# A change to a kernel

A Trainium2 kernel in Tile. Each change is traced through the code before it is run; then its result is given, and at the end why.

## The inputs

From the reference program:

~~~python
D_MODEL = 2048
BATCH = 1
SEQ = 256
DEPTH = 1
HEAD_DIM = 128
N_HEADS_MOBA = 8
N_HEADS_SB = 8
D_MOBA = N_HEADS_MOBA * HEAD_DIM
D_SB = N_HEADS_SB * HEAD_DIM
D_MIX = D_MOBA + D_SB
D_QKV = 3 * D_MIX
D_FF = 4 * D_MODEL
MOBA_BLOCK = 256
MOBA_TOPK = 3
MOBA_Q_CHUNK = 16
SB_Q_BLOCK = 128
ROPE_THETA = 500000.0
ROPE_DIMS = HEAD_DIM // 4
EPS = 1e-6
NEG = -1e30
kernel_name = "hymba_moba_stickbreaking_sqrelu_block"
_drawn_inputs = setup_inputs
def setup_inputs(seed: int = 0) -> dict:
    key = jax.random.key(seed)
    ks = jax.random.split(key, 12)
    f32 = jnp.float32
    x = jax.random.normal(ks[0], (BATCH, SEQ, D_MODEL), f32)
    mix_norm_g = 1.0 + 0.02 * jax.random.normal(ks[1], (DEPTH, D_MODEL), f32)
    w_in = jax.random.normal(ks[2], (DEPTH, D_MODEL, D_QKV), f32) * D_MODEL ** -0.5
    moba_out_g = 1.0 + 0.02 * jax.random.normal(ks[3], (DEPTH, D_MOBA), f32)
    sb_out_g = 1.0 + 0.02 * jax.random.normal(ks[4], (DEPTH, D_SB), f32)
    w_out = jax.random.normal(ks[5], (DEPTH, D_MIX, D_MODEL), f32) * D_MIX ** -0.5
    mlp_norm_g = 1.0 + 0.02 * jax.random.normal(ks[6], (DEPTH, D_MODEL), f32)
    w_up = jax.random.normal(ks[7], (DEPTH, D_MODEL, D_FF), f32) * D_MODEL ** -0.5
    w_down = jax.random.normal(ks[8], (DEPTH, D_FF, D_MODEL), f32) * D_FF ** -0.5
    final_norm_g = 1.0 + 0.02 * jax.random.normal(ks[9], (D_MODEL,), f32)
    return {"x": x, "mix_norm_g": mix_norm_g, "w_in": w_in, "moba_out_g": moba_out_g,
            "sb_out_g": sb_out_g, "w_out": w_out, "mlp_norm_g": mlp_norm_g,
            "w_up": w_up, "w_down": w_down, "final_norm_g": final_norm_g}
def setup_inputs(seed=0):
    import zlib
    import numpy as np
    out = dict(_drawn_inputs(seed))
    spreads = {}
    factors = {'moba_out_g': 5.659, 'sb_out_g': 5.394, 'mlp_norm_g': 3.699, 'final_norm_g': 2.786}
    for name, (base, spread) in spreads.items():
        noise = np.random.default_rng([zlib.crc32(name.encode()), seed]).standard_normal(out[name].shape)
        drawn = base * np.exp(spread * noise) if base else spread * noise
        out[name] = __import__('jax').numpy.asarray(drawn.astype(out[name].dtype))
    for name, factor in factors.items():
        out[name] = (out[name] * factor).astype(out[name].dtype)
    return out
~~~

## The kernel

This version passes the check below.

~~~python
from contextlib import ExitStack
import numpy as np
import concourse.bass as bass
import concourse.tile as tile
from concourse import mybir
from concourse._compat import with_exitstack
F32 = mybir.dt.float32
F32R = mybir.dt.float32r
AF = mybir.ActivationFunctionType
ALU = mybir.AluOpType
AX = mybir.AxisListType
P = 128
S = 256
D = 2048
DH = 128
NH = 8
DG = NH * DH
DQKV = 6 * DG
DFF = 4 * D
HALF = 16
THETA = 500000.0
EPS = 1e-6
NEG = -1e30
SCALE = DH ** -0.5
KI = 4
WARM0, WARM1 = 12, 6
CW = 512
def shape_constants():
    inv = (THETA ** (-np.arange(HALF, dtype=np.float32) / HALF)).astype(np.float32)
    ang = np.arange(S, dtype=np.float32)[None, :] * inv[:, None]
    c, s = np.cos(ang, dtype=np.float32), np.sin(ang, dtype=np.float32)
    out = np.zeros((P, 2 * S + 3 * P), np.float32)
    out[:2 * HALF, :S] = np.concatenate([c, c])
    out[:2 * HALF, S:2 * S] = np.concatenate([-s, s])
    diag = np.where(np.arange(P)[None, :] <= np.arange(P)[:, None], 0.0, NEG)
    out[:, 2 * S:2 * S + P] = diag
    out[:, 2 * S + 2 * P:] = diag
    return out
@with_exitstack
def layer(ctx: ExitStack, tc, x, mix_g, w_in, moba_g, sb_g, w_out, mlp_g, w_up, w_down, fin_g,
          consts, out):
    nc = tc.nc
    pool = lambda name, bufs=1, **k: ctx.enter_context(tc.tile_pool(name=name, bufs=bufs, **k))
    cp = pool("cp")
    rawp = pool("rawp", 3)
    hlp = pool("hlp", 3)
    acc = pool("acc", 6, space=bass.MemoryType.PSUM)
    att = pool("att", 2, space=bass.MemoryType.PSUM)
    ctx.enter_context(tc.manual_schedule())
    xs = cp.tile([P, 2, D], F32, name="xs")
    xv = x.rearrange("(t p) d -> p t d", p=P)
    grow = cp.tile([2 * HALF, P], F32, name="grow")
    gmix = cp.tile([HALF, P], F32, name="gmix")
    cst = cp.tile([P, 2 * S + 3 * P], F32, name="cst")
    cosr, sinr, dmask = cst[:32, :S], cst[:32, S:2 * S], cst[:, 2 * S:]
    def load_x(c):
        nc.sync.dma_start(xs[:, :, c * CW:(c + 1) * CW], xv[:, :, c * CW:(c + 1) * CW])
    ident = cp.tile([P, P], F32, name="ident")
    onesw = cp.tile([P, S], F32, name="onesw")
    nc.gpsimd.memset(onesw, 1.0)
    ones = onesw[:, :P]
    nc.gpsimd.affine_select(out=ident, in_=ones, pattern=[[-1, P]], compare_op=ALU.is_equal,
                            fill=0.0, base=0, channel_multiplier=1)
    mhalf = cp.tile([P, 2], F32, name="mhalf")
    nc.gpsimd.memset(mhalf, -0.5)
    items = []
    for h in range(2):
        for kind in ("q", "v", "k"):
            base = 3 * DG + {"q": 0, "k": 1, "v": 2}[kind] * DG + h * CW
            items += [("b" + kind, h, j, w_in, j * KI * P, base) for j in range(4)]
    for h in range(2):
        for kind in ("q", "v", "k"):
            base = {"q": 0, "k": 1, "v": 2}[kind] * DG + h * CW
            items += [("a" + kind, h, j, w_in, j * KI * P, base) for j in range(4)]
    for g in (1, 0):
        for c in (0, 2):
            items += [("o", (g, n), j, w_out, g * DG + j * KI * P, n * CW) for j in range(2) for n in (c, c + 1)]
    for hf in range(2):
        for c in range(8):
            items += [("u", (hf, c), j, w_up, j * KI * P, hf * 4096 + c * CW) for j in range(4)]
        for c in range(4):
            items += [("d", (hf, c), j, w_down, hf * 4096 + j * KI * P, c * CW) for j in range(8)]
    raws, parts = {}, {}
    def fetch(i):
        if i >= len(items):
            return
        _, _, _, w, k0, c0 = items[i]
        raw = rawp.tile([P, KI, CW], F32, name="raw")
        raws[i] = raw
        src = w[k0:k0 + KI * P, c0:c0 + CW].rearrange("(k p) c -> p k c", p=P)
        step = 1 if i == 0 else KI
        for k in range(0, KI, step):
            nc.sync.dma_start(raw[:, k:k + step], src[:, k:k + step])
    def split_hi(i, ks=slice(0, KI)):
        if i >= len(items):
            return
        if i not in parts:
            parts[i] = (hlp.tile([P, KI, CW], F32R, name="wh"), hlp.tile([P, KI, CW], F32R, name="wl"))
        nc.scalar.activation(parts[i][0][:, ks], raws[i][:, ks], AF.Copy)
    def split_lo(i, ks=slice(0, KI)):
        if i >= len(items):
            return
        wh, wl = parts[i]
        nc.vector.tensor_sub(wl[:, ks], raws[i][:, ks], wh[:, ks].bitcast(F32))
    def split_k(i, k, n=1):
        split_hi(i, slice(k, k + n))
        split_lo(i, slice(k, k + n))
    def rms_scale(r, ss, n):
        nc.vector.tensor_scalar(r, ss, 1.0 / n, EPS, op0=ALU.mult, op1=ALU.add)
        nc.gpsimd.tensor_tensor(r, r, mhalf[:, :r.shape[-1]], op=ALU.pow)
    junk = cp.tile([P, CW], F32, name="junk")
    g48 = cp.tile([P, 48], F32, name="g48")
    actT = cp.tile([P, 16, 2 * S], F32R, name="actT")
    def to_columns(src, gcol, kts, between=None):
        ps = [att.tile([P, 512], F32, name="att") for _ in range(2)]
        for n, k in enumerate(kts):
            for t in range(2):
                c = n // 2 * S + t * P
                nc.tensor.transpose(ps[n % 2][:, c:c + P], src[:, t, k * P:(k + 1) * P], ident)
        for n, k in enumerate(kts):
            g = g48[:, gcol + k:gcol + k + 1]
            src_ps = ps[n % 2][:, n // 2 * S:(n // 2 + 1) * S]
            hi, lo = actT[:, k, 0:S], actT[:, k, S:2 * S]
            nc.scalar.activation(hi, src_ps, AF.Copy, scale=g)
            nc.vector.scalar_tensor_tensor(lo, src_ps, g, hi.bitcast(F32), op0=ALU.mult, op1=ALU.subtract)
            if between:
                between(n)
    load_x(0)
    nc.scalar.dma_start(gmix, mix_g.rearrange("(k p) -> k p", p=P))
    for i in range(3):
        fetch(i)
        load_x(i + 1)
    ss1 = cp.tile([P, 2, 4], F32, name="ss1")
    r1 = cp.tile([P, 2], F32, name="r1")
    r1b = cp.tile([P, S], F32, name="r1b")
    def x_piece(c, n):
        def between(k):
            if k % 2:
                for j in range(k - 1, k + 1, n):
                    split_k(c, j, n)
        to_columns(xs, 0, list(range(4 * c, 4 * c + 4)), between)
    def x_square(c):
        for t in range(2):
            nc.scalar.activation(junk, xs[:, t, c * CW:(c + 1) * CW], AF.Square, accum_out=ss1[:, t, c:c + 1])
    def x_scale():
        nc.vector.tensor_reduce(r1, ss1, axis=AX.X, op=ALU.add)
        rms_scale(r1, r1, D)
        for t in range(2):
            nc.vector.tensor_scalar(junk[:, t * P:(t + 1) * P], ident, r1[:, t:t + 1], None, op0=ALU.mult)
    def x_spread():
        ps = att.tile([P, 512], F32, name="att")
        for t in range(2):
            nc.tensor.matmul(ps[:, t * P:(t + 1) * P], ones, junk[:, t * P:(t + 1) * P], start=True, stop=True)
        nc.scalar.copy(r1b, ps[:, :S])
    idle = acc.tile([P, 512], F32, name="acc")
    def warm(n):
        for _ in range(n):
            nc.tensor.transpose(idle[:, :P], ident, ident)
    nc.scalar.copy(junk[:, :1], mhalf[:, :1])
    warm(WARM0)
    gps = att.tile([P, 512], F32, name="att")
    nc.tensor.transpose(gps[:, :16], gmix, ident[:16, :16])
    nc.vector.tensor_copy(g48[:, :16], gps[:, :16])
    x_piece(0, 1)
    warm(WARM1)
    def small_operands():
        nc.scalar.dma_start(grow[0:16], mlp_g.rearrange("(k p) -> k p", p=P))
        nc.scalar.dma_start(grow[16:24], moba_g.rearrange("(k p) -> k p", p=P))
        nc.scalar.dma_start(grow[24:32], sb_g.rearrange("(k p) -> k p", p=P))
        nc.scalar.dma_start(cst, consts)
    def gains():
        ps = att.tile([P, 512], F32, name="att")
        nc.tensor.transpose(ps[:, :32], grow, ident[:32, :32])
        nc.vector.tensor_copy(g48[:, 16:48], ps[:, :32])
    def w_stationary(i, ps, j, nj, done):
        wh, wl = parts.pop(i)
        mk = [(m, k) for m in range(4) for k in range(KI)]
        if i < 3:
            mk = [(m, k) for k in range(KI) for m in range(4)]
        for n, (m, k) in enumerate(mk):
            kt = j * KI + k
            first, last = j == 0 and k == 0, j == nj - 1 and k == KI - 1
            nc.tensor.matmul(ps[m], wh[:, k, m * P:(m + 1) * P], actT[:, kt, :], start=first, stop=False)
            nc.tensor.matmul(ps[m][:, S:2 * S], wl[:, k, m * P:(m + 1) * P], actT[:, kt, 0:S],
                             start=False, stop=last)
            if last:
                done(m)
            if n == (3 if i < 3 else 7):
                yield
    def x_part(i, ps, j, nj, xT, k0, t, done):
        wh, wl = parts[i]
        for k in range(KI):
            kt = k0 + j * KI + k
            first, last = j == 0 and k == 0, j == nj - 1 and k == KI - 1
            hi, lo = xT[:, kt, t * P:(t + 1) * P], xT[:, kt, S + t * P:S + (t + 1) * P]
            nc.tensor.matmul(ps[t], hi, wh[:, k, :], start=first, stop=False)
            nc.tensor.matmul(ps[t], hi, wl[:, k, :], start=False, stop=False)
            nc.tensor.matmul(ps[t], lo, wh[:, k, :], start=False, stop=last)
        if last:
            done(t)
    def x_stationary(i, ps, j, nj, xT, k0, done):
        for t in range(2):
            x_part(i, ps, j, nj, xT, k0, t, done)
            if t == 0:
                yield
        parts.pop(i)
    LOOK = 2
    hooks = {}
    def at(slot, f, *a):
        hooks.setdefault(slot, []).append((f, a))
    def run_hooks(slot):
        for f, a in hooks.pop(slot, []):
            f(*a)
    state = {"i": 0}
    def step(work):
        i = state["i"]
        state["i"] += 1
        fetch(i + 3)
        h0, h1 = slice(0, KI // 2), slice(KI // 2, KI)
        ahead = i + LOOK if i >= LOOK else len(items)
        if i > LOOK:
            split_hi(ahead, h0)
        for _ in work(i):
            run_hooks(2 * i)
            split_hi(ahead, h1 if i > LOOK else slice(0, KI))
            split_lo(ahead, h0)
        run_hooks(2 * i + 1)
        split_lo(ahead, h1)
        del raws[i]
    for c in range(3):
        at(2 * c, x_piece, c + 1, 2)
    at(5, small_operands)
    for c in range(4):
        at((4, 5, 7, 9)[c], x_square, c)
    at(10, gains)
    at(10, x_scale)
    at(12, x_spread)
    with ExitStack() as phase:
        qkvp = phase.enter_context(tc.tile_pool(name="qkvp", bufs=2))
        aw = phase.enter_context(tc.tile_pool(name="aw", bufs=2))
        op = phase.enter_context(tc.tile_pool(name="op", bufs=1))
        oT = op.tile([P, 16, 2 * S], F32R, name="oT")
        osq = op.tile([P, S], F32, name="osq")
        rg = op.tile([P, 2, 2], F32, name="rg")
        def qk_out(dst, ps, m):
            low = aw.tile([P, S], F32, name="low")
            nc.scalar.copy(low, ps[:, S:2 * S])
            nc.vector.tensor_add(dst[:, m, :], ps[:, 0:S], low)
        def qk_scale(dst, m, rope):
            if rope:
                rot = aw.tile([32, 2, S], F32, name="rot", bufs=1)
                nc.vector.stream_shuffle(rot[:, 0], dst[:32, m, :], [(r + HALF) % 32 for r in range(32)])
                nc.vector.tensor_mul(rot[:, 0], rot[:, 0], sinr)
                nc.vector.tensor_mul(rot[:, 1], dst[:32, m, :], cosr)
                nc.vector.tensor_add(dst[:32, m, :], rot[:, 0], rot[:, 1])
            nc.gpsimd.tensor_mul(dst[:, m, :], dst[:, m, :], r1b)
        def scores(qT, kT, m):
            ps = att.tile([P, 512], F32, name="att")
            nc.tensor.matmul(ps[:, 0:P], qT[:, m, 0:P], kT[:, m, 0:P], start=True, stop=True)
            nc.tensor.matmul(ps[:, P:3 * P], qT[:, m, P:S], kT[:, m, :], start=True, stop=True)
            return ps
        def probs_sb(qT, kT, m, box):
            ps = scores(qT, kT, m)
            a = aw.tile([P, 3 * P], F32, name="prob", bufs=4)
            s = aw.tile([P, 3 * P], F32, name="stay")
            c = aw.tile([P, 3 * P], F32, name="cum")
            nc.scalar.activation(a, ps[:, :3 * P], AF.Sigmoid, scale=SCALE)
            nc.scalar.activation(s, ps[:, :3 * P], AF.Sigmoid, scale=-SCALE)
            for b in (0, 2):
                blk = slice(b * P, (b + 1) * P)
                nc.gpsimd.affine_select(out=a[:, blk], in_=a[:, blk], pattern=[[-1, P]], compare_op=ALU.is_gt,
                                        fill=0.0, base=0, channel_multiplier=1)
                nc.gpsimd.affine_select(out=s[:, blk], in_=s[:, blk], pattern=[[-1, P]], compare_op=ALU.is_gt,
                                        fill=1.0, base=0, channel_multiplier=1)
            for lo, hi in ((0, P), (P, 3 * P)):
                nc.vector.tensor_tensor_scan(c[:, lo:hi][:, ::-1], s[:, lo:hi][:, ::-1], onesw[:, :hi - lo], 1.0,
                                             op0=ALU.mult, op1=ALU.mult)
            n = 3 * P - 1
            nc.vector.tensor_mul(a[:, :n], a[:, :n], c[:, 1:])
            box[m] = a
        def probs_moba(qT, kT, m, box):
            ps = scores(qT, kT, m)
            a = aw.tile([P, 3 * P], F32, name="prob", bufs=4)
            st = aw.tile([P, 4], F32, name="st")
            nc.vector.scalar_tensor_tensor(a, ps[:, :3 * P], SCALE, dmask, op0=ALU.mult, op1=ALU.add)
            for t, (lo, hi) in enumerate(((0, P), (P, 3 * P))):
                nc.vector.tensor_reduce(st[:, t:t + 1], a[:, lo:hi], axis=AX.X, op=ALU.max, negate=True)
                nc.scalar.activation(a[:, lo:hi], a[:, lo:hi], AF.Exp, bias=st[:, t:t + 1],
                                     accum_out=st[:, 2 + t:3 + t])
            nc.vector.reciprocal(st[:, 2:4], st[:, 2:4])
            for t, (lo, hi) in enumerate(((0, P), (P, 3 * P))):
                nc.vector.tensor_scalar(a[:, lo:hi], a[:, lo:hi], st[:, 2 + t:3 + t], None, op0=ALU.mult)
            box[m] = a
        def turn(m, box, tbox):
            a = box.pop(m)
            ps = att.tile([P, 512], F32, name="att")
            for b in range(3):
                nc.tensor.transpose(ps[:, b * P:(b + 1) * P], a[:, b * P:(b + 1) * P], ident)
            aT = aw.tile([P, 3 * P], F32, name="aT")
            nc.scalar.copy(aT, ps[:, :3 * P])
            tbox[m] = aT
        def values(g, h, m, vs, tbox):
            aT = tbox.pop(m)
            e = g * NH + h * 4 + m
            col = slice(m * P, (m + 1) * P)
            ps = att.tile([P, 512], F32, name="att")
            nc.tensor.matmul(ps[:, :S], vs[:, 0, col], aT[:, :S], start=True, stop=False)
            nc.tensor.matmul(ps[:, P:S], vs[:, 1, col], aT[:, S:3 * P], start=False, stop=True)
            gain = g48[:, 32 + e:33 + e]
            hi, lo = oT[:, e, 0:S], oT[:, e, S:2 * S]
            fresh = h == 0 and m == 0
            sq = osq if fresh else aw.tile([P, S], F32, name="sq")
            nc.scalar.activation(hi, ps[:, :S], AF.Copy, scale=gain)
            nc.scalar.activation(sq, ps[:, :S], AF.Square)
            nc.vector.scalar_tensor_tensor(lo, ps[:, :S], gain, hi.bitcast(F32), op0=ALU.mult, op1=ALU.subtract)
            if not fresh:
                nc.gpsimd.tensor_add(osq, osq, sq)
        def group_scale(g):
            ps = att.tile([P, 512], F32, name="att")
            for t in range(2):
                nc.tensor.matmul(ps[:, t:t + 1], osq[:, t * P:(t + 1) * P], ones[:, 0:1], start=True, stop=True)
            nc.vector.tensor_copy(rg[:, g, :], ps[:, 0:2])
            rms_scale(rg[:, g, :], rg[:, g, :], DG)
        for gi, (g, h) in enumerate(((1, 0), (1, 1), (0, 0), (0, 1))):
            rope = g == 0
            gap, d1, d2 = (3, 4, 5) if gi == 3 else (4, 5, 7)
            qT = qkvp.tile([P, 4, S], F32, name="qT")
            kT = qkvp.tile([P, 4, S], F32, name="kT")
            vs = qkvp.tile([P, 2, CW], F32, name="vs")
            def v_out(t):
                if t == 0:
                    nc.scalar.activation(vs[:, 0, :], ps[0], AF.Copy, scale=r1[:, 0:1])
                else:
                    nc.vector.tensor_scalar(vs[:, 1, :], ps[1], r1[:, 1:2], None, op0=ALU.mult)
            def head_out(kind, m):
                dst = qT if kind == "q" else kT
                qk_out(dst, ps[m], m)
                if kind == "q":
                    at(2 * state["i"] + (6 if gi == 0 else 0) + 2 * m, qk_scale, dst, m, rope)
                elif m == 0:
                    qk_scale(dst, m, rope)
                else:
                    at(2 * state["i"] + gap * m - 1, qk_scale, dst, m, rope)
            for kind in "qvk":
                ps = [acc.tile([P, 512], F32, name="acc") for _ in range(2 if kind == "v" else 4)]
                for j in range(4):
                    if kind == "v":
                        step(lambda i: x_stationary(i, ps, j, 4, actT, 0, v_out))
                    else:
                        step(lambda i: w_stationary(i, ps, j, 4, lambda m: head_out(kind, m)))
            box, tbox = {}, {}
            i0 = 2 * state["i"]
            probs = probs_moba if g == 0 else probs_sb
            for m in range(4):
                at(i0 + 2 + gap * m, probs, qT, kT, m, box)
                at(i0 + 2 + gap * m + d1, turn, m, box, tbox)
                at(i0 + 2 + gap * m + d2, values, g, h, m, vs, tbox)
            if h == 1:
                at(i0 + 2 + gap * 3 + d2 + 2, group_scale, g)
        ssx = op.tile([P, 2, 4], F32, name="ssx")
        def o_out(g, c, ps, t):
            cs = slice(c * CW, (c + 1) * CW)
            nc.vector.scalar_tensor_tensor(xs[:, t, cs], ps[t], rg[:, g, t:t + 1], xs[:, t, cs],
                                           op0=ALU.mult, op1=ALU.add)
            if g == 0:
                nc.scalar.activation(junk[:, :CW], xs[:, t, cs], AF.Square, accum_out=ssx[:, t, c:c + 1])
        for g in (1, 0):
            for c in (0, 2):
                ps = [[acc.tile([P, 512], F32, name="acc") for _ in range(2)] for _ in range(2)]
                for j in range(2):
                    for n in range(2):
                        step(lambda i: x_stationary(i, ps[n], j, 2, oT, g * NH,
                                                    lambda t: o_out(g, c + n, ps[n], t)))
                        if g == 0 and j == 1:
                            at(2 * state["i"], to_columns, xs, 16, list(range(4 * (c + n), 4 * (c + n) + 4)))
        r2 = cp.tile([P, 2], F32, name="r2")
        nc.vector.tensor_reduce(r2, ssx, axis=AX.X, op=ALU.add)
        nc.vector.tensor_scalar(r2, r2, 1.0 / D, EPS, op0=ALU.mult, op1=ALU.add)
        nc.vector.reciprocal(r2, r2)
    mp = pool("mp")
    mw = pool("mw", 3)
    fgb = mp.tile([P, D], F32, name="fgb")
    def load_fgb():
        nc.scalar.dma_start(fgb, fin_g.rearrange("(o d) -> o d", o=1).to_broadcast([P, D]))
    at(2 * state["i"] + 16, load_fgb)
    uT = mp.tile([P, 32, 2 * S], F32R, name="uT")
    ssf = mp.tile([P, 2, 4], F32, name="ssf")
    rf = mp.tile([P, 2], F32, name="rf")
    def up_out(ps, f):
        low = mw.tile([P, S], F32, name="ulow")
        u = mw.tile([P, S], F32, name="u")
        hi, lo = uT[:, f, 0:S], uT[:, f, S:2 * S]
        nc.scalar.copy(low, ps[:, S:2 * S])
        nc.vector.tensor_add(u, ps[:, 0:S], low)
        nc.vector.scalar_tensor_tensor(u, u, 0.0, u, op0=ALU.max, op1=ALU.mult)
        nc.scalar.activation(hi, u, AF.Copy)
        nc.gpsimd.tensor_sub(lo, u, hi.bitcast(F32))
    def d_out(hf, c, ps, t):
        cs = slice(c * CW, (c + 1) * CW)
        nc.vector.scalar_tensor_tensor(xs[:, t, cs], ps[t], r2[:, t:t + 1], xs[:, t, cs],
                                       op0=ALU.mult, op1=ALU.add)
        if hf == 1:
            nc.scalar.activation(junk[:, :CW], xs[:, t, cs], AF.Square, accum_out=ssf[:, t, c:c + 1])
            if c < 3:
                nc.vector.tensor_mul(xs[:, t, cs], xs[:, t, cs], fgb[:, cs])
            if c == 2:
                nc.vector.tensor_reduce(rf[:, t:t + 1], ssf[:, t, :3], axis=AX.X, op=ALU.add)
                nc.vector.tensor_scalar(rf[:, t:t + 1], rf[:, t:t + 1], 1.0 / D, EPS, op0=ALU.mult, op1=ALU.add)
            if c == 3:
                finish(t)
    def finish(t):
        r = rf[:, t:t + 1]
        nc.vector.scalar_tensor_tensor(r, ssf[:, t, 3:4], 1.0 / D, r, op0=ALU.mult, op1=ALU.add)
        nc.gpsimd.tensor_tensor(r, r, mhalf[:, :1], op=ALU.pow)
        for c in range(4):
            cs = slice(c * CW, (c + 1) * CW)
            o = xs[:, t, cs]
            if c % 2:
                if c == 3:
                    nc.vector.scalar_tensor_tensor(o, o, r, fgb[:, cs], op0=ALU.mult, op1=ALU.mult)
                else:
                    nc.scalar.activation(o, o, AF.Copy, scale=r)
                nc.scalar.dma_start(out[t * P:(t + 1) * P, cs], o)
            else:
                nc.vector.tensor_scalar(o, o, r, None, op0=ALU.mult)
                nc.sync.dma_start(out[t * P:(t + 1) * P, cs], o)
    for hf in range(2):
        for c in range(8):
            ps = [acc.tile([P, 512], F32, name="acc") for _ in range(4)]
            for j in range(4):
                step(lambda i: w_stationary(i, ps, j, 4, lambda m: up_out(ps[m], c * 4 + m)))
        for c in range(4):
            ps = [acc.tile([P, 512], F32, name="acc") for _ in range(2)]
            tail = 2 if hf == 1 and c == 3 else 0
            for j in range(8 - tail):
                step(lambda i: x_stationary(i, ps, j, 8, uT, 0, lambda t: d_out(hf, c, ps, t)))
    for t in range(2):
        for j in range(8 - tail, 8):
            x_part(len(items) - 8 + j, ps, j, 8, uT, 0, t, lambda t: d_out(hf, c, ps, t))
_INS = ["x", "mix_norm_g", "w_in", "moba_out_g", "sb_out_g", "w_out", "mlp_norm_g", "w_up", "w_down",
        "final_norm_g"]
def kernel(**inputs):
    import concourse.bacc as _bacc
    from concourse.bass_utils import run_bass_kernel_spmd as _run
    nc = _bacc.Bacc("TRN2", target_bir_lowering=False, num_devices=1)
    arrays, args = {}, []
    for name in _INS:
        a = np.asarray(inputs[name])
        a = np.ascontiguousarray(a[0] if name != "final_norm_g" else a)
        arrays[f"in_{name}"] = a
    arrays["in_consts"] = shape_constants()
    for name, a in arrays.items():
        args.append(nc.dram_tensor(name, a.shape, mybir.dt.from_np(a.dtype), kind="ExternalInput").ap())
    o = nc.dram_tensor("out_0", (S, D), F32, kind="ExternalOutput").ap()
    with tile.TileContext(nc) as tc:
        layer(tc, *args, o)
    r = _run(nc, [arrays], core_ids=[0])
    return r.results[0]["out_0"].reshape(1, S, D)
~~~

## The check

Each version is built for the chip and then run in the instruction-level simulator with its race detector on. The run must end, and the outputs must be finite and agree with the reference within bounds. A version can fail by a data race, a semaphore race, a deadlock, NaN or inf, wrong values, a read of memory that it has not written, or a refusal by the build. The simulator fills memory that was never written with NaN and refuses most reads of bytes that still belong to an earlier tile. Tile gives a tile its slot at its first write; tiles of one tag take their slots in the order in which the code first writes them, while other ready work may be reordered; a deadlock over slots is found when the kernel is built.

## Change 1, to the kernel above

~~~diff
--- before.py
+++ after.py
@@ -53,8 +53,11 @@
     gmix = cp.tile([HALF, P], F32, name="gmix")
     cst = cp.tile([P, 2 * S + 3 * P], F32, name="cst")
     cosr, sinr, dmask = cst[:32, :S], cst[:32, S:2 * S], cst[:, 2 * S:]
-    def load_x(c):
-        nc.sync.dma_start(xs[:, :, c * CW:(c + 1) * CW], xv[:, :, c * CW:(c + 1) * CW])
+    def load_x(c0, c1, queue=None):
+        (queue or nc.sync).dma_start(xs[:, :, c0:c1], xv[:, :, c0:c1])
+    load_x(0, CW // 2)
+    nc.scalar.dma_start(gmix, mix_g.rearrange("(k p) -> k p", p=P))
+    load_x(CW // 2, CW, nc.scalar)
     ident = cp.tile([P, P], F32, name="ident")
     onesw = cp.tile([P, S], F32, name="onesw")
     nc.gpsimd.memset(onesw, 1.0)
@@ -125,11 +128,9 @@
             nc.vector.scalar_tensor_tensor(lo, src_ps, g, hi.bitcast(F32), op0=ALU.mult, op1=ALU.subtract)
             if between:
                 between(n)
-    load_x(0)
-    nc.scalar.dma_start(gmix, mix_g.rearrange("(k p) -> k p", p=P))
     for i in range(3):
         fetch(i)
-        load_x(i + 1)
+        load_x((i + 1) * CW, (i + 2) * CW)
     ss1 = cp.tile([P, 2, 4], F32, name="ss1")
     r1 = cp.tile([P, 2], F32, name="r1")
     r1b = cp.tile([P, S], F32, name="r1b")
@@ -139,6 +140,8 @@
                 for j in range(k - 1, k + 1, n):
                     split_k(c, j, n)
         to_columns(xs, 0, list(range(4 * c, 4 * c + 4)), between)
+    def x_first(k0):
+        to_columns(xs, 0, [k0, k0 + 1], lambda n: split_k(0, k0 + n))
     def x_square(c):
         for t in range(2):
             nc.scalar.activation(junk, xs[:, t, c * CW:(c + 1) * CW], AF.Square, accum_out=ss1[:, t, c:c + 1])
@@ -161,7 +164,7 @@
     gps = att.tile([P, 512], F32, name="att")
     nc.tensor.transpose(gps[:, :16], gmix, ident[:16, :16])
     nc.vector.tensor_copy(g48[:, :16], gps[:, :16])
-    x_piece(0, 1)
+    x_first(0)
     warm(WARM1)
     def small_operands():
         nc.scalar.dma_start(grow[0:16], mlp_g.rearrange("(k p) -> k p", p=P))
@@ -185,17 +188,17 @@
                              start=False, stop=last)
             if last:
                 done(m)
-            if n == (3 if i < 3 else 7):
+            if n == (3 if i < 3 else 7) or (i == 0 and n == 7):
                 yield
-    def x_part(i, ps, j, nj, xT, k0, t, done):
+    def x_part(i, ps, j, nj, xT, k0, t, done, cols=slice(0, CW)):
         wh, wl = parts[i]
         for k in range(KI):
             kt = k0 + j * KI + k
             first, last = j == 0 and k == 0, j == nj - 1 and k == KI - 1
             hi, lo = xT[:, kt, t * P:(t + 1) * P], xT[:, kt, S + t * P:S + (t + 1) * P]
-            nc.tensor.matmul(ps[t], hi, wh[:, k, :], start=first, stop=False)
-            nc.tensor.matmul(ps[t], hi, wl[:, k, :], start=False, stop=False)
-            nc.tensor.matmul(ps[t], lo, wh[:, k, :], start=False, stop=last)
+            nc.tensor.matmul(ps[t][:, cols], hi, wh[:, k, cols], start=first, stop=False)
+            nc.tensor.matmul(ps[t][:, cols], hi, wl[:, k, cols], start=False, stop=False)
+            nc.tensor.matmul(ps[t][:, cols], lo, wh[:, k, cols], start=False, stop=last)
         if last:
             done(t)
     def x_stationary(i, ps, j, nj, xT, k0, done):
@@ -220,14 +223,16 @@
         ahead = i + LOOK if i >= LOOK else len(items)
         if i > LOOK:
             split_hi(ahead, h0)
-        for _ in work(i):
-            run_hooks(2 * i)
+        for part, _ in enumerate(work(i)):
+            run_hooks((i, part) if part else 2 * i)
             split_hi(ahead, h1 if i > LOOK else slice(0, KI))
             split_lo(ahead, h0)
         run_hooks(2 * i + 1)
         split_lo(ahead, h1)
         del raws[i]
-    for c in range(3):
+    at(0, x_first, 2)
+    at((0, 1), x_piece, 1, 2)
+    for c in range(1, 3):
         at(2 * c, x_piece, c + 1, 2)
     at(5, small_operands)
     for c in range(4):
@@ -384,7 +389,7 @@
         nc.scalar.dma_start(fgb, fin_g.rearrange("(o d) -> o d", o=1).to_broadcast([P, D]))
     at(2 * state["i"] + 16, load_fgb)
     uT = mp.tile([P, 32, 2 * S], F32R, name="uT")
-    ssf = mp.tile([P, 2, 4], F32, name="ssf")
+    ssf = mp.tile([P, 2, 5], F32, name="ssf")
     rf = mp.tile([P, 2], F32, name="rf")
     def up_out(ps, f):
         low = mw.tile([P, S], F32, name="ulow")
@@ -395,35 +400,39 @@
         nc.vector.scalar_tensor_tensor(u, u, 0.0, u, op0=ALU.max, op1=ALU.mult)
         nc.scalar.activation(hi, u, AF.Copy)
         nc.gpsimd.tensor_sub(lo, u, hi.bitcast(F32))
+    def d_add(ps, t, c0, c1):
+        nc.vector.scalar_tensor_tensor(xs[:, t, c0:c1], ps[t][:, c0 % CW:c0 % CW + c1 - c0], r2[:, t:t + 1],
+                                       xs[:, t, c0:c1], op0=ALU.mult, op1=ALU.add)
+    def d_square(t, c0, c1, n):
+        nc.scalar.activation(junk[:, :c1 - c0], xs[:, t, c0:c1], AF.Square, scale=float(D) ** -0.5,
+                             accum_out=ssf[:, t, n:n + 1])
+    def d_gain(t, c0, c1):
+        nc.vector.tensor_mul(xs[:, t, c0:c1], xs[:, t, c0:c1], fgb[:, c0:c1])
     def d_out(hf, c, ps, t):
-        cs = slice(c * CW, (c + 1) * CW)
-        nc.vector.scalar_tensor_tensor(xs[:, t, cs], ps[t], r2[:, t:t + 1], xs[:, t, cs],
-                                       op0=ALU.mult, op1=ALU.add)
+        c0, c1 = c * CW, (c + 1) * CW
+        d_add(ps, t, c0, c1)
         if hf == 1:
-            nc.scalar.activation(junk[:, :CW], xs[:, t, cs], AF.Square, accum_out=ssf[:, t, c:c + 1])
+            d_square(t, c0, c1, c)
             if c < 3:
-                nc.vector.tensor_mul(xs[:, t, cs], xs[:, t, cs], fgb[:, cs])
+                d_gain(t, c0, c1)
             if c == 2:
                 nc.vector.tensor_reduce(rf[:, t:t + 1], ssf[:, t, :3], axis=AX.X, op=ALU.add)
-                nc.vector.tensor_scalar(rf[:, t:t + 1], rf[:, t:t + 1], 1.0 / D, EPS, op0=ALU.mult, op1=ALU.add)
-            if c == 3:
-                finish(t)
-    def finish(t):
+                nc.vector.tensor_scalar(rf[:, t:t + 1], rf[:, t:t + 1], EPS, None, op0=ALU.add)
+    def finish(t, n, edge):
         r = rf[:, t:t + 1]
-        nc.vector.scalar_tensor_tensor(r, ssf[:, t, 3:4], 1.0 / D, r, op0=ALU.mult, op1=ALU.add)
+        nc.vector.tensor_add(r, ssf[:, t, n:n + 1], r)
         nc.gpsimd.tensor_tensor(r, r, mhalf[:, :1], op=ALU.pow)
-        for c in range(4):
-            cs = slice(c * CW, (c + 1) * CW)
-            o = xs[:, t, cs]
-            if c % 2:
-                if c == 3:
-                    nc.vector.scalar_tensor_tensor(o, o, r, fgb[:, cs], op0=ALU.mult, op1=ALU.mult)
-                else:
-                    nc.scalar.activation(o, o, AF.Copy, scale=r)
-                nc.scalar.dma_start(out[t * P:(t + 1) * P, cs], o)
+        halfway = 3 * CW + CW // 2
+        for c0, c1, by in ((0, CW, "v"), (CW, 2 * CW, "s"), (halfway, D, "v"), (2 * CW, 3 * CW, "v"),
+                           (3 * CW, halfway, "s")):
+            o = xs[:, t, c0:c1]
+            if by == "s" and c0 < edge:
+                nc.scalar.activation(o, o, AF.Copy, scale=r)
+            elif c0 < edge:
+                nc.vector.tensor_scalar(o, o, r, None, op0=ALU.mult)
             else:
-                nc.vector.tensor_scalar(o, o, r, None, op0=ALU.mult)
-                nc.sync.dma_start(out[t * P:(t + 1) * P, cs], o)
+                nc.vector.scalar_tensor_tensor(o, o, r, fgb[:, c0:c1], op0=ALU.mult, op1=ALU.mult)
+            (nc.scalar if by == "s" else nc.sync).dma_start(out[t * P:(t + 1) * P, c0:c1], o)
     for hf in range(2):
         for c in range(8):
             ps = [acc.tile([P, 512], F32, name="acc") for _ in range(4)]
@@ -434,9 +443,19 @@
             tail = 2 if hf == 1 and c == 3 else 0
             for j in range(8 - tail):
                 step(lambda i: x_stationary(i, ps, j, 8, uT, 0, lambda t: d_out(hf, c, ps, t)))
-    for t in range(2):
+    for j in range(8 - tail, 8):
+        x_part(len(items) - 8 + j, ps, j, 8, uT, 0, 0, lambda t: d_out(hf, c, ps, t))
+    finish(0, 3, 3 * CW)
+    for h in range(2):
+        c0, c1 = 3 * CW + h * CW // 2, 3 * CW + (h + 1) * CW // 2
         for j in range(8 - tail, 8):
-            x_part(len(items) - 8 + j, ps, j, 8, uT, 0, t, lambda t: d_out(hf, c, ps, t))
+            x_part(len(items) - 8 + j, ps, j, 8, uT, 0, 1, lambda t: d_add(ps, t, c0, c1),
+                   slice(c0 % CW, c0 % CW + CW // 2))
+        d_square(1, c0, c1, 3 + h)
+        if h == 0:
+            d_gain(1, c0, c1)
+            nc.vector.tensor_add(rf[:, 1:2], rf[:, 1:2], ssf[:, 1, 3:4])
+    finish(1, 4, 3 * CW + CW // 2)
 _INS = ["x", "mix_norm_g", "w_in", "moba_out_g", "sb_out_g", "w_out", "mlp_norm_g", "w_up", "w_down",
         "final_norm_g"]
 def kernel(**inputs):
~~~

### Trace

1. The hunks in order.
 - `load_x` takes a column range and a queue. `xs` columns 0:256 load on sync, then `gmix` and `xs` columns 256:512 load on scalar, all ahead of the memsets.
 - The fetch loop loads 512-column pieces 1 to 3 of `xs`.
 - `x_first(k0)` is new: `to_columns` on two k-tiles, plus `split_k(0, ...)`. It touches tag `att`, `actT`, and the `wh`/`wl` tiles of item 0.
 - `x_first(0)` replaces `x_piece(0, 1)`.
 - `w_stationary` yields a second time for i == 0, at n == 7.
 - `x_part` gains `cols` on PSUM and weight columns.
 - `step` enumerates yields, with hook key `(i, part)` for later parts. `x_first(2)` goes to slot 0, `x_piece(1, 2)` to `(0, 1)`.
 - `ssf` grows to 5 columns. `d_add`, `d_square` and `d_gain` are split out, and `finish` takes `n, edge`.
 - The tail runs t=0 whole, then t=1 in two 256-column halves of one bank.

2. Loads. Columns 0:256 and 256:512 of `xs` are disjoint, and pieces 1 to 3 cover 512:2048, so all 2048 columns are written. `gmix` is written before `nc.tensor.transpose(gps[:, :16], gmix, ...)`. Is a load on two queues unordered against its readers? k-tiles 0 and 1 read columns 0:256, and k-tiles 2 and 3 read 256:512. The Trainium skill's DMA page says that one queue does not order completion, only the completion semaphore does. Tile places a wait for each write that a reader needs. This closes.

3. `x_first(0)`. `to_columns(xs, 0, [0, 1], ...)`: n=0 uses `ps[0]` columns 0:256, n=1 uses `ps[1]` columns 0:256. Both `att` tiles are written and read, so the two slots turn over after `gps`. `between` calls `split_k(0, 0)` and then `split_k(0, 1)`. The first finds `0 not in parts` and makes a pair, called A here. A receives `wh[:, 0]`, `wl[:, 0]`, `wh[:, 1]` and `wl[:, 1]`. k=2 and k=3 of A are still unwritten.

4. Step 0, first trip. `fetch(3)` runs. `ahead` is `len(items)` because 0 < LOOK, so the splits return at once. `work(0)` is the generator `w_stationary(0, ps, 0, 4, ...)`. Its body starts on the first next with `wh, wl = parts.pop(i)`, so `parts` no longer holds key 0 and the generator's locals name pair A. With k outermost, n=0..3 use k=0, which A holds; then it yields.

5. The first hook. `part` is 0, so `run_hooks(0)` calls `x_first(2)`. Its `to_columns` writes `actT[:, 2]` and `actT[:, 3]`, ahead of the matmuls that use them. Does its `split_k(0, 2)` write the same pair A? `split_hi(0, slice(2, 3))` tests `if i not in parts`. Key 0 was popped in step 4, so `parts[0] = (hlp.tile(...), hlp.tile(...))` makes a second pair B. `nc.scalar.activation(parts[i][0][:, ks], ...)` writes B's k=2, and `split_lo` takes `wh, wl = parts[i]`, again B. `split_k(0, 3)` fills k=3 of B. Nothing copies from B to A.

6. The rest of step 0. The generator resumes with n=4..7, k=1, held by A. It yields at n=7, and `(0, 1)` runs `x_piece(1, 2)` for item 1. Then n=8 is k=2, m=0: `nc.tensor.matmul(ps[m], wh[:, k, ...], actT[:, kt, :], ...)` reads `wh[:, 2, 0:128]` of A. Who wrote those bytes? `x_first(0)` wrote only k=0 and 1, `x_first(2)` wrote B, and the look-ahead splits of step 0 return. No other call splits item 0. n=8..15 read k=2 and 3 of A's `wh` and `wl`, none of them written.

7. Could A's slot hold earlier data under that address? `hlp` has three slots per tag, and A is the first tile of both tags, so those bytes were never written by this pool's tiles. The read is of unwritten memory on every schedule, since no instruction that writes it exists. In the earlier version `x_piece(0, 1)` split all four k before step 0 popped the pair, so the pop was harmless there.

8. Does pair B block a slot and stop the build first? B has writers and no reader, so its release follows its own writes. Tag order is A, B, item 1, item 2 over three slots. Item 2 is written in step 1, after A's matmuls in program order; A is released by those. No cycle is visible.

9. Tail, PSUM. For t=1, j is 6 and 7, so `first` is False and no start flag clears the bank; the bits from j=0 stay set. `d_add` of columns 0:256 shares a bank with the matmuls to 256:512. Tile serializes two engines in one bank, which meets the PSUM page's bank × quadrant collision rule. The bank collision is closed.

10. Tail, numbers. `Square` with scale D^-0.5 sums to ss/D, and `rf` holds three pieces plus EPS. t=0 adds `ssf` column 3 and uses edge 1536, so 1536:2048 takes `fgb` in `finish`. t=1 adds columns 3 and 4; 1536:1792 gets `d_gain` and the Copy scale, and 1792:2048 gets `fgb`. The five ranges cover 0:2048 once. Closed.

11. Weighing. The loads hold. The certain fault is met in the first projection: matmuls at k=2 and 3 of item 0 read `wh`/`wl` parts that no instruction writes, because `parts.pop` precedes the hook that fills them. NaN would spread from that read into q of the stick-breaking group, but the unwritten read is met first. The forecast is a read of never-written memory.

Verdict before the run: it reads memory that it has not written, or goes out of bounds (chance of passing: 3 in 100).

### Result

The version read memory that it had not written, or went out of bounds.

~~~text
RuntimeError: Attempt to read data for sbuf tensor wh_128 (id: 22) accessed memory that's uninitialized
~~~

## Why change 1 failed

Another version passed the same check. Against the failing version (the hunks that bear on the fault; 5 others are left out):

~~~diff
--- before.py
+++ after.py
@@ -176,7 +176,7 @@
         nc.tensor.transpose(ps[:, :32], grow, ident[:32, :32])
         nc.vector.tensor_copy(g48[:, 16:48], ps[:, :32])
     def w_stationary(i, ps, j, nj, done):
-        wh, wl = parts.pop(i)
+        wh, wl = parts[i]
         mk = [(m, k) for m in range(4) for k in range(KI)]
         if i < 3:
             mk = [(m, k) for k in range(KI) for m in range(4)]
@@ -190,20 +190,21 @@
                 done(m)
             if n == (3 if i < 3 else 7) or (i == 0 and n == 7):
                 yield
-    def x_part(i, ps, j, nj, xT, k0, t, done, cols=slice(0, CW)):
+        parts.pop(i)
+    def x_part(i, ps, j, nj, xT, k0, t, done, cols=slice(0, CW), j0=0):
         wh, wl = parts[i]
         for k in range(KI):
             kt = k0 + j * KI + k
-            first, last = j == 0 and k == 0, j == nj - 1 and k == KI - 1
+            first, last = j == j0 and k == 0, j == nj - 1 and k == KI - 1
             hi, lo = xT[:, kt, t * P:(t + 1) * P], xT[:, kt, S + t * P:S + (t + 1) * P]
-            nc.tensor.matmul(ps[t][:, cols], hi, wh[:, k, cols], start=first, stop=False)
-            nc.tensor.matmul(ps[t][:, cols], hi, wl[:, k, cols], start=False, stop=False)
-            nc.tensor.matmul(ps[t][:, cols], lo, wh[:, k, cols], start=False, stop=last)
+            nc.tensor.matmul(ps[t][:, :cols.stop - cols.start], hi, wh[:, k, cols], start=first, stop=False)
+            nc.tensor.matmul(ps[t][:, :cols.stop - cols.start], hi, wl[:, k, cols], start=False, stop=False)
+            nc.tensor.matmul(ps[t][:, :cols.stop - cols.start], lo, wh[:, k, cols], start=False, stop=last)
         if last:
             done(t)
     def x_stationary(i, ps, j, nj, xT, k0, done):
         for t in range(2):
-            x_part(i, ps, j, nj, xT, k0, t, done)
+            x_part(i, ps, j, nj[t], xT, k0, t, done)
             if t == 0:
                 yield
         parts.pop(i)
~~~

The deciding rule comes from the code: `split_hi` makes a new pair whenever `i not in parts`. `x_first(0)` fills only k=0 and 1 of item 0's first pair. In step 0 `w_stationary` begins with `wh, wl = parts.pop(i)`, keeping that pair in locals and removing key 0. After four k=0 groups it yields, and `run_hooks(0)` calls `x_first(2)`. Its `split_k(0, 2)` finds no key and allocates a second pair, so k=2 and 3 land there. The resumed generator does k=1, then at n=8 reads `wh[:, 2, ...]` of the first pair, which no instruction writes.

The message names only `wh_128` and no instruction, so that it is item 0's first `wh`, read at n=8, is likely. The word "uninitialized" fits a first tile.

The earlier kernel also popped first, but `x_piece(0, 1)` had split all four k before step 0.

The repair's `wh, wl = parts[i]`, with `parts.pop(i)` moved past the loop, keeps key 0 alive, so `x_first(2)` completes the same pair. This is a cure.

A chip would be harmed: by the code these matmuls multiply leftover SBUF bytes instead of the weights (not run).

The trace in hindsight. Steps 4 to 6 decided it: pop, yield, second pair, then n=8 on k=2 of the first pair. The message confirms the unwritten read of a `wh` tile.

Step 8 is false in "B has writers and no reader": `split_lo` reads B's `wh` through `wh[:, ks].bitcast(F32)`, and only B's `wl` has no reader. Its conclusion that no slot cycle blocks the build agrees with the run, which reached the simulator.

The result does not settle steps 9 and 10: the failing run stopped before the tail. The trace named no second fault.

To carry over. When filling of a buffer is spread over hooks run at a generator's yields, check whether the consumer removes the buffer's dictionary key before the last fill, since a create-if-missing lookup then fills a different tile.
